# Rescheduling of the attention value products and output copies inside the per-step order, with the step count of the output-projection loop

A Trainium2 kernel in Tile, reviewed for correctness before it was run.

## The reference

~~~python
import math
import jax, jax.numpy as jnp
from jax import lax
import numpy as np
D_MODEL = 1024
BATCH = 1
SEQ = 1024
DEPTH = 2
N_MIXERS = 2
CONV_WIDTH = 3
HEAD_DIM = 64
N_Q_HEADS = D_MODEL // HEAD_DIM
N_KV_HEADS = 4
GROUP = N_Q_HEADS // N_KV_HEADS
WINDOW = 128
BLOCK = 128
D_FF = ((8 * D_MODEL // 3 + 255) // 256) * 256
QKV_WIDTH = (N_Q_HEADS + 2 * N_KV_HEADS) * HEAD_DIM
N_CONV_LAYERS = (DEPTH + 1) // 2
N_ATTN_LAYERS = DEPTH // 2
EPS = 1e-6
kernel_name = "hybrid_shortconv_swa_sink_alibi_swiglu"
def rmsnorm(x, gain):
    xf = x.astype(jnp.float32)
    r = lax.rsqrt(jnp.mean(xf * xf, axis=-1, keepdims=True) + EPS)
    return (xf * r).astype(x.dtype) * gain
def alibi_slopes():
    h = jnp.arange(1, N_Q_HEADS + 1, dtype=jnp.float32)
    return jnp.exp2(-8.0 * h / N_Q_HEADS)
def short_conv_mixer(h, w_in, conv_w, w_out):
    d = h.shape[-1]
    bcx = h @ w_in
    b_gate, c_gate, xv = jnp.split(bcx, 3, axis=-1)
    u = b_gate * xv
    y = lax.conv_general_dilated(
        u, conv_w[:, None, :].astype(u.dtype),
        window_strides=(1,), padding=[(CONV_WIDTH - 1, 0)],
        dimension_numbers=('NWC', 'WIO', 'NWC'), feature_group_count=d)
    return (c_gate * y) @ w_out
def swa_sink_attention(h, w_qkv, q_gain, k_gain, sinks, w_o):
    bsz, s, _ = h.shape
    nb = s // BLOCK
    qkv = h @ w_qkv
    q_end = N_Q_HEADS * HEAD_DIM
    k_end = q_end + N_KV_HEADS * HEAD_DIM
    q = qkv[..., :q_end].reshape(bsz, s, N_KV_HEADS, GROUP, HEAD_DIM)
    k = qkv[..., q_end:k_end].reshape(bsz, s, N_KV_HEADS, HEAD_DIM)
    v = qkv[..., k_end:].reshape(bsz, s, N_KV_HEADS, HEAD_DIM)
    q = rmsnorm(q, q_gain)
    k = rmsnorm(k, k_gain)
    qb = q.reshape(bsz, nb, BLOCK, N_KV_HEADS, GROUP, HEAD_DIM)
    def band(t):
        tp = jnp.pad(t, ((0, 0), (BLOCK, 0), (0, 0), (0, 0)))
        tb = tp.reshape(bsz, nb + 1, BLOCK, N_KV_HEADS, HEAD_DIM)
        return jnp.concatenate([tb[:, :-1], tb[:, 1:]], axis=2)
    kw = band(k)
    vw = band(v)
    scale = 1.0 / math.sqrt(HEAD_DIM)
    scores = jnp.einsum('bnqkgd,bnskd->bnkgqs', qb, kw).astype(jnp.float32) * scale
    qi = jnp.arange(BLOCK)[:, None]
    kj = jnp.arange(2 * BLOCK)[None, :]
    dist = qi + BLOCK - kj
    key_pos = (jnp.arange(nb) * BLOCK - BLOCK)[:, None, None] + kj[None]
    mask = (dist >= 0)[None] & (dist < WINDOW)[None] & (key_pos >= 0)
    slopes = alibi_slopes().reshape(N_KV_HEADS, GROUP)
    alibi = -slopes[:, :, None, None] * dist.astype(jnp.float32)[None, None]
    scores = scores + alibi[None, None]
    scores = jnp.where(mask[None, :, None, None], scores, -jnp.inf)
    sink = sinks.astype(jnp.float32).reshape(N_KV_HEADS, GROUP)
    sink_col = jnp.broadcast_to(sink[None, None, :, :, None, None],
                                scores.shape[:-1] + (1,))
    logits = jnp.concatenate([scores, sink_col], axis=-1)
    p = jax.nn.softmax(logits, axis=-1)[..., :-1]
    out = jnp.einsum('bnkgqs,bnskd->bnqkgd', p.astype(vw.dtype), vw)
    out = out.reshape(bsz, s, N_Q_HEADS * HEAD_DIM)
    return out @ w_o
def swiglu_ffn(h, w_gate_up, w_down):
    gu = h @ w_gate_up
    g, u = jnp.split(gu, 2, axis=-1)
    return (jax.nn.silu(g) * u) @ w_down
def setup_inputs(seed: int = 0) -> dict:
    key = jax.random.key(seed)
    ks = jax.random.split(key, 14)
    f32 = jnp.float32
    d = D_MODEL
    def w(k, shape, fan_in):
        return jax.random.normal(k, shape, f32) * (fan_in ** -0.5)
    return {
        "x": jax.random.normal(ks[0], (BATCH, SEQ, d), f32),
        "conv_w_in": w(ks[1], (N_CONV_LAYERS, d, 3 * d), d),
        "conv_w": w(ks[2], (N_CONV_LAYERS, CONV_WIDTH, d), CONV_WIDTH),
        "conv_w_out": w(ks[3], (N_CONV_LAYERS, d, d), d),
        "attn_w_qkv": w(ks[4], (N_ATTN_LAYERS, d, QKV_WIDTH), d),
        "attn_q_gain": 1.0 + 0.05 * jax.random.normal(ks[5], (N_ATTN_LAYERS, HEAD_DIM), f32),
        "attn_k_gain": 1.0 + 0.05 * jax.random.normal(ks[6], (N_ATTN_LAYERS, HEAD_DIM), f32),
        "attn_sinks": 0.5 * jax.random.normal(ks[7], (N_ATTN_LAYERS, N_Q_HEADS), f32),
        "attn_w_o": w(ks[8], (N_ATTN_LAYERS, N_Q_HEADS * HEAD_DIM, d), N_Q_HEADS * HEAD_DIM),
        "norm_mixer": 1.0 + 0.05 * jax.random.normal(ks[9], (DEPTH, d), f32),
        "norm_ffn": 1.0 + 0.05 * jax.random.normal(ks[10], (DEPTH, d), f32),
        "ffn_w_gate_up": w(ks[11], (DEPTH, d, 2 * D_FF), d),
        "ffn_w_down": w(ks[12], (DEPTH, D_FF, d), D_FF),
    }
def reference(x, conv_w_in, conv_w, conv_w_out, attn_w_qkv, attn_q_gain, attn_k_gain,
              attn_sinks, attn_w_o, norm_mixer, norm_ffn, ffn_w_gate_up, ffn_w_down):
    for i in range(DEPTH):
        h = rmsnorm(x, norm_mixer[i])
        j = i // N_MIXERS
        if i % N_MIXERS == 0:
            mix = short_conv_mixer(h, conv_w_in[j], conv_w[j], conv_w_out[j])
        else:
            mix = swa_sink_attention(h, attn_w_qkv[j], attn_q_gain[j], attn_k_gain[j],
                                     attn_sinks[j], attn_w_o[j])
        x = x + mix
        h = rmsnorm(x, norm_ffn[i])
        x = x + swiglu_ffn(h, ffn_w_gate_up[i], ffn_w_down[i])
    return x
_drawn_inputs = setup_inputs
def setup_inputs(seed=0):
    import zlib
    import numpy as np
    out = dict(_drawn_inputs(seed))
    spreads = {}
    factors = {'attn_q_gain': 6.288, 'attn_k_gain': 6.275, 'attn_sinks': 200.0}
    for name, (base, spread) in spreads.items():
        noise = np.random.default_rng([zlib.crc32(name.encode()), seed]).standard_normal(out[name].shape)
        drawn = base * np.exp(spread * noise) if base else spread * noise
        out[name] = __import__('jax').numpy.asarray(drawn.astype(out[name].dtype))
    for name, factor in factors.items():
        out[name] = (out[name] * factor).astype(out[name].dtype)
    return out
~~~

## The kernel before

This version failed with a data race:

~~~text
PsumBankConflict: PSUM bank conflict (core 0): PE WRITE(acc_1195_8419) and the earlier PE WRITE(acc_1195_8419) both use PSUM bank 3, partitions 0-31, and nothing orders them: the earlier instruction is PE instruction #4729 and engine PE is only synchronized with PE instructions through #4718. PSUM collision: two Tensor Engine matmuls from different row tiles (stationary operands at SBUF partitions 0 and 64, tiling mode 64x128) write the same PSUM bank quadrant (partitions 0-127 and 0-127) without ordering. The PE array runs different row tiles of one tiling mode concurrently; on trn2 this is NRT error 1004 (PSUM_COLLISION) at 4 or more fp32 columns per matmul and silently wrong sums at 1-2 columns. Order the two with a semaphore wait, or put them on different banks. (neuron-cc's scheduler fences such pairs, in a pass concourse does not run; Tile serializes the accesses to each PSUM bank.)
Prior Instruction I-8702 :  PE Matmult out=[dt.float32@acc_1195_8419_set:[[512, 128], [1, 256]]] in=[dt.float32r@G1_1225_8635_set+256:[[768, 64], [1, 256]], dt.float32r@A4_1181_8312_set+512:[[2048, 64], [1, 128]]] start_tensor_calc=False stop_tensor_calc=True tile_size=(64, 128) tile_position=(0, 0) 
[cut]
~~~

Parts that the change does not touch are left out, as marked.

~~~python
import heapq
from collections import deque
from contextlib import ExitStack
from types import SimpleNamespace
import concourse.bass as bass
import concourse.tile as tile
from concourse import mybir
from concourse._compat import with_exitstack
F32 = mybir.dt.float32
F32R = mybir.dt.float32r
AF = mybir.ActivationFunctionType
ALU = mybir.AluOpType
P = 128
D = 1024
T = 1024
NK = D // P
NB = T // P
HD = 64
NH = 16
DFF = 2816
NF = DFF // P
NCONV = 3
EPS = 1e-6
MASKED = -1e30
NKV = 4
HEADS = list(range(NH))
SLOPES = [2.0 ** (-8.0 * (h + 1) / NH) for h in HEADS]
C_GAIN = 0
C_CONV = C_GAIN + 4 * NK
C_SINK = C_CONV + NCONV * NK
C_QG = C_SINK + NK
C_KG = C_QG + 1
C_INVS = C_KG + 1
C_NEGS = C_INVS + NH
C_ONES = C_NEGS + NK
C_HALF = C_ONES + 1
C_ID = C_HALF + 2
C_DIST = C_ID + P
SUB = P // 2
KEYS = 3 * SUB
C_END = C_DIST + KEYS
LAG = 6
QUERY_ORDER = (0, 5, 2, 6, 1, 3, 4)
KEY_ORDER = (0, 1, 5, 2, 6, 3, 4)
KEYS_AS_PAIR = 4
STREAMED = (5, 2, 3, 4)
ORDER = "SPTMEDkoPHLVOPK"
EARLY = 4
REST = 2
WARM = 9
KINDS = 7
SUMS = {2: 3, 3: 0, 5: 2, 6: 1}
GROUP = 4
HALF = T // 2
RING = 8
PAIRS = NF // 2
SLOTS = (PAIRS + 1) // 2
MM = 0.2265
LEAD = 13.0
@with_exitstack
def trunk_kernel(ctx: ExitStack, tc: tile.TileContext, xT, small, w_in, w_out, w_q, w_v, w_o, w_gu, w_dn, out):
    nc = tc.nc
    sb = ctx.enter_context(tc.tile_pool(name="sb", bufs=1))
    pm = ctx.enter_context(tc.tile_pool(name="pm", bufs=1, space=bass.MemoryType.PSUM))
    dve, act, pool, pe = nc.vector, nc.scalar, nc.gpsimd, nc.tensor
    uid = [0]
    def slot(tag, shape=(P, D), dtype=F32, bufs=1):
        uid[0] += 1
        return sb.tile(list(shape), dtype, tag=tag, name=f"{tag}_{uid[0]}", bufs=bufs)
    def pair_slot(tag):
        return slot(tag, (P, 2, D), F32R)
    def bank(tag):
        uid[0] += 1
        return pm.tile([P, 512], F32, tag=tag, name=f"{tag}_{uid[0]}", bufs=4 if tag == "acc" else 1)
    def plain(ap):
        return ap.bitcast(F32)
    class Weights:
        def __init__(self, tags=None):
            self.tags = tags
            self.raw = slot(tags[0]) if tags else slot("WR", bufs=2)
            self.hi = self.lo = None
        def alloc(self):
            if self.tags:
                self.hi, self.lo = (slot(t, dtype=F32R) for t in self.tags[1:])
                return
            self.hi = slot("WH", dtype=F32R, bufs=2)
            self.lo = slot("WL", dtype=F32R, bufs=2)
        def load(self, src, k0, n):
            c = slice(k0 * P, (k0 + n) * P)
            nc.sync.dma_start(self.raw[:, c].rearrange("p (k c) -> p k c", c=P), src)
        def load_pairs(self, src, k0, n):
            c = slice(k0 * P, (k0 + n) * P)
            p = slice(k0 // 2 * P, (k0 + n + 1) // 2 * P)
            nc.sync.dma_start(
                self.raw[:, c].rearrange("p (k e c) -> p e k c", e=min(n, 2), c=P),
                src[:, k0 % 2 if n == 1 else 0 : k0 % 2 + 1 if n == 1 else 2, p].rearrange("p e (k c) -> p e k c", c=P),
            )
        def split(self, k0, n, hi_eng, lo_eng):
            c = slice(k0 * P, (k0 + n) * P)
            if self.hi is None:
                self.alloc()
            if hi_eng is act:
                act.copy(self.hi[:, c], self.raw[:, c])
            else:
                hi_eng.tensor_copy(self.hi[:, c], self.raw[:, c])
            lo_eng.tensor_tensor(self.lo[:, c], self.raw[:, c], plain(self.hi)[:, c], ALU.subtract)
    def load_w(src, n, hi_eng=act, lo_eng=dve):
        w = Weights()
        w.load(src, 0, n)
        w.split(0, n, hi_eng, lo_eng)
        return w
    SPARE = ("P0", "P1")
    class Acc:
        def __init__(self, tags=("acc", "acc")):
            self.parts = [(bank(tags[h]), slice(h * 512, h * 512 + 512)) for h in (0, 1)]
        def half(self, h):
            return self.parts[h][0]
    def product_step(ps, w, xs, k, first, last):
        wh = w.hi[:, k * P : (k + 1) * P]
        wl = w.lo[:, k * P : (k + 1) * P]
        for j in (0, 1):
            for h in (0, 1):
                c = slice(h * 512, h * 512 + 512)
                pe.matmul(ps.half(h), wh, xs[:, j, c], start=first and j == 0, stop=False)
            yield
        for h in (0, 1):
            c = slice(h * 512, h * 512 + 512)
            pe.matmul(ps.half(h), wl, xs[:, 0, c], start=False, stop=last)
        yield
    def product(ps, w, operands, n=None):
        n = n or len(operands)
        for k in range(n):
            yield from product_step(ps, w, operands[k], k, k == 0, k == n - 1)
# ... lines 134 to 149 left out
    X = [slot(f"X{k}") for k in range(NK)]
# ... lines 151 to 227 left out
    def issue_behind(op, other, reason):
        info = mybir.DependencyInfo(mybir.DependencyClass.NoSync, mybir.DependencyReason.DATA)
        tc.add_manual_dep(op.ins, other.ins.name, info, reason=reason)
    def conv_layer(follow):
# ... lines 232 to 256 left out
        for k in range(NK):
# ... lines 258 to 261 left out
            if k == 4:
                nc.sync.dma_start(cst[:, C_SINK:], small[:, C_SINK:])
            if k < 2 or k % 2 == 0:
                n = 1 if k < 2 else 2
                for w in (wb, wx, wc):
# ... lines 267 to 279 left out
        for k in (NK - 2, NK - 1):
            for ps, w in ((ps_b, wb), (ps_x, wx), (ps_c, wc)):
                line.work(6, run, product_step(ps, w, xs[k], k, False, k == NK - 1))
        rows = [None, None]
        r = {}
# ... lines 285 to 387 left out
        for _ in range(3 * NK):
            line.work(2, next, c1)
        keep("c1", ps_c1, "G9", line.end + 0.05)
        Y = {}
# ... lines 392 to 412 left out
        def unit_product(u, k, tag, direct):
            kind, j = plan_[u]
            name = {0: "a", 1: "b1", 2: "a", 3: "a", 4: "a", 5: "b", 6: "b" if direct else "b6"}[k]
            get = bank_at(u, name, tag)
            start = k in (0, 1, 5) or k == 6 and not direct
            ops_of = lambda: B[k]
            w1, w2 = sources(u)
# ... lines 420 to 423 left out
            else:
# ... lines 425 to 428 left out
                }
                ring_granule(4, ops_of, 0, get, start, True, raw_of=raw_of.get(k) or (lambda: units[u, "s", k]))
            t = line.end
            def sa(i):
# ... lines 433 to 538 left out
        R = {}
# ... lines 540 to 573 left out
        C_OF = {0: (0, 0), 1: (0, 0), 2: (0, 1), 3: (1, 1), 4: (1, 0), 5: (1, 1), 6: (0, 1)}
# ... lines 575 to 579 left out
        def out_product(u, k):
            srcs = {0: w_out[2 * u][:, 0], 1: w_out[2 * u][:, 1], 4: w_out[2 * u + 1][:, 1]}
            src = srcs[k] if k in srcs else out_sums[SUMS[k], u][:, 0 : 4 * P]
            name = {1: "d1", 5: "e", 6: "e"}.get(k, "d")
            tag = "acc" if k in (0, 2, 3, 4) else f"P{u % 2}" if k == 1 or u < 2 else "acc"
            get = bank_at(("out", u), name, tag)
            ring_granule(4, lambda: Z[k], 0, get, k in (0, 1, 5), True, src=src, lead=19.0 if k == 6 else LEAD)
# ... lines 587 to 690 left out
    class Line:
# ... lines 692 to 696 left out
        def at(self, t, f, *args):
            self.n += 1
            heapq.heappush(self.heap, (t, self.n, f, args))
        def work(self, n, f, *args):
            self.parts.append((self.end, f, args))
            self.end += n * MM
# ... lines 703 to 770 left out
    def scheme(line, ring_tags, before=None):
# ... lines 772 to 805 left out
        def granule_work(it, n, ops_of, j, bank_of, start, stop):
            for e in range(n):
                def three(e=e):
# ... lines 809 to 815 left out
                    pe.matmul(ps, w[:, 1, c], x[:, 0, :], start=False, stop=last, skip_group_check=True)
                line.work(3, three)
        def ring_granule(n, ops_of, j, bank_of, start, stop, src=None, raw_of=None, room=None, split=True, lo_eng=dve, lead=LEAD):
            it = {}
# ... lines 820 to 823 left out
            if split:
                split_granule(it, raw_of, n, room or ring_room, t - lead, lo_eng)
            granule_work(it, n, ops_of, j, bank_of, start, stop)
            if split and room is None:
# ... lines 828 to 847 left out
    def operands_of(line, slots):
        B = {k: [] for k in range(KINDS)}
# ... lines 850 to 861 left out
    def channel_mixer(layer, next_stage, src_of, operands, raw_tags, extra_tags, keep_tags, slots, begin_with=(), first_w=None, line=None, lead_in=None, before=None, follow=None):
        line = line or Line()
        at = line.at
        for t, f in begin_with:
# ... lines 866 to 875 left out
        def tail_weights(h, m, t):
            it = {}
            c = slice(0, n_op * P)
            if keep_tags is None:
# ... lines 880 to 889 left out
                return lambda: (it["w"].hi, it["w"].lo)
            if h == 0 and m in (first_w or ()):
                kept[m] = first_w[m]
            elif h == 0:
# ... lines 894 to 906 left out
        def tail_part(h, m, ks):
# ... lines 908 to 911 left out
            for k in ks:
                def three(k=k):
# ... lines 914 to 919 left out
                    pe.matmul(ps, lo[:, kc], xs[:, 0, c], start=False, stop=k == n_op - 1, skip_group_check=True)
                line.work(3, three)
        begun = set()
        def tail_item(h, m, k0=0):
# ... lines 924 to 1083 left out
        H = {}
        def silu(x):
            state["silu"] = act.activation(x, x, AF.Silu)
        def unit_product(u, k, tag, direct):
            other = whole and not direct
            name = {0: "a", 1: "b1", 2: "a", 3: "a", 4: "a", 5: "b", 6: "b6" if other else "b"}[k]
            get = bank_at(u, name, tag)
            start = k in (0, 1, 5) or other and k == 6
            ops_of = lambda: B[k]
            if u < GROUP:
                srcs = {0: w_gu[layer, u][:, 0], 1: w_gu[layer, u][:, 1], 4: w_gu[layer, NF + u][:, 1]}
                if k < 3 and not whole or k == 0:
                    it = early[k, u]
                    granule_work(it, 4, ops_of, 0, get, start, True)
# ... lines 1098 to 1102 left out
            else:
# ... lines 1104 to 1107 left out
                }
                ring_granule(4, ops_of, 0, get, start, True, raw_of=raw_of.get(k) or (lambda: units[u, "s", k]))
            t = line.end
            e = {}
# ... lines 1112 to 1167 left out
            if k == (4 if other else 6):
                if u % 2:
# ... lines 1170 to 1180 left out
                    def stores():
                        nc.gpsimd.dma_start(dst[6, q], H[u][:, hi_half])
                        nc.gpsimd.dma_start(dst[2:4, q].rearrange("k p c -> p k c"), tt["a"])
                        nc.gpsimd.dma_start(dst[4:6, q].rearrange("k p c -> p k c"), tt["b"])
                    d = 3.0 if u == 1 or other else -1.0
                    at(t + 5.6 - d, f)
                    at(t + 9.2 - d, g)
                    at(t + 11.0 - d, stores)
        def bank_tag(u, k):
            return "acc" if k in (0, 2, 3, 4) else f"P{u % 2}" if k == 1 or u < 2 else "acc"
        for k in (0, 1, 6, 5, 2, 3, 4) if whole else (0, 1, 2, 3, 4, 5, 6):
            for u in range(GROUP):
# ... lines 1193 to 1216 left out
        HB = {k: {} for k in range(KINDS)}
# ... lines 1218 to 1332 left out
        for g in range(3):
            for u in range(0 if g else 2, GROUP):
                down_product(u, 0, [g])
        assert abs(line.end - begin - GROUP * down) < 1e-3
        for k in range(1, KINDS):
            if k == KINDS - 1 and next_stage is not None:
# ... lines 1339 to 1346 left out
        E = mybir.EngineType
# ... lines 1348 to 1351 left out
    def attention_layer():
# ... lines 1353 to 1488 left out
        def keys_and_values():
# ... lines 1490 to 1523 left out
            def part(g, e, i):
# ... lines 1525 to 1527 left out
                raw = key_raw[g]
                rows, rest = (slice(x * HD, (x + 1) * HD) for x in (e, 1 - e))
                if i == 0:
                    act.copy(hi[rows, e, :], raw[rows, :])
                elif i == 1:
                    dve.tensor_copy(hi[rest, e, :], raw[rows, :])
                elif i == 2:
                    eng = dve if (g, e) == (0, 0) else pool
                    eng.tensor_tensor(lo[rows, e, :], raw[rows, :], plain(hi[rows, e, :]), ALU.subtract)
                else:
                    act.copy(lo[rest, e, :], plain(lo[rows, e, :]))
            it["part"] = part
            def project_values(q):
                def f():
                    it["v", q] = project_v(q)
                line.work(51, f)
            project_values(0)
            line.work(4, mean)
            at(line.end + 0.05, token_rows)
            project_values(1)
            operand_sums(3, ("G8", "G10", "G9", "G11"), line.end + 0.1)
            first_pairs()
        Q = {}
        O = {}
        sums = {}
        least = {}
        S = {}
        PT = {}
        parts = {}
        PV = {}
# ... lines 1558 to 1641 left out
        def first_pairs():
# ... lines 1643 to 1675 left out
            def stats_work(g):
                line.work(4, stats, g)
                t = line.end
                at(t + 0.1, log, g)
# ... lines 1680 to 1683 left out
            def rows_work(g, q):
                line.work(2, rows, g, q)
                at(line.end + 0.05, scale, g, q)
            first = keep_q(0, lambda: raw_of_even(0), steps=True)
            for j in range(n_first):
                begins[j] = line.end
                u, k = seq[j]
                for p in range(NK // 2):
                    line.work(3, of_product, j, p)
                    if p == 1 and j == 7:
                        rows_work(0, 0)
# ... lines 1695 to 1698 left out
                    if (j, p) in ((11, 3), (12, 0), (12, 1), (12, 2)):
                        line.work(1, first.stats, {(11, 3): 4, (12, 0): 6, (12, 1): 0, (12, 2): 2}[j, p], 2)
                    if (j, p) == (12, 2):
                        for d, f in ((0.1, first.mean), (0.5, first.guess), (0.9, first.newton), (1.2, first.wide0), (2.9, first.wide1)):
                            at(line.end + d, f)
                    if p == 1 and j == 13:
                        line.work(2, first.rows0)
                t = line.end
                finish(u, k, lambda f, t=t: at(t + 0.05, f))
# ... lines 1708 to 1738 left out
            at(begins[13] + 0.1, score_buffers)
            pos["free"] = "P3"
            t = line.end
            at(t - 0.5, first.hi0)
# ... lines 1743 to 1752 left out
        def keep_q(i, raw_of, side=None, later=0, steps=False):
# ... lines 1754 to 1760 left out
            def stats_of(b0=0, n=NB):
                if "st" not in t:
                    t["st"] = bank(pos["free"])
                for b in range(b0, b0 + n, 2):
                    head_stats(t["st"], t["side"][b // 4][:, b % 4 * P : (b % 4 + 2) * P], b, 2)
# ... lines 1766 to 1782 left out
            def part_lo(h, e, eng=pool):
                rows, rest = halves(e)
                q = Q[i][h]
                eng.tensor_tensor(q[rest, :, e, :], raw_half(h, rows), plain(q)[rows, :, e, :], ALU.subtract)
            rows_of = lambda h: scale_rows(t["raw"], t["side"][h], h, bank(pos["free"]))
            wide_of = lambda h: spread(pool, t["side"][h], t["y"][:, 4 * h : 4 * h + 4, :])
            if steps:
# ... lines 1790 to 1830 left out
        def key_blocks(b):
            return [1] if b == 0 else [0, 1]
        def sub_keys(b, sub):
            s = 2 * b + sub
            k0 = max(s - 2, 0) * SUB
            return k0, (s + 1) * SUB - k0
        def scores(i, b):
            hi, lo = kz[i // 4]
            g = i // 2 % 2
            ps = bank("P0").rearrange("p (e c) -> p e c", e=2)
            for sub in (0, 1):
                k0, n = sub_keys(b, sub)
                kc = slice(k0, k0 + n)
                q = Q[i][b // 4][:, (2 * b + sub) % 8].rearrange("p e q -> p (e q)")
                pe.matmul(ps[:, sub, 0:n], q, hi[:, g, kc], start=True, stop=False)
                pe.matmul(ps[:, sub, 0:n], q, lo[:, g, kc], start=False, stop=True)
            S[i, b] = {"ps": ps}
        def maxima(i, b):
# ... lines 1849 to 1852 left out
            u["s"], u["live"], u["mx"] = s, [], []
            for sub in (0, 1):
                _, n = sub_keys(b, sub)
                end = (1 + sub) * KEYS
                live = s[:, end - n : end]
                mx = least[i // 2, b // 4][:, (2 * b + sub) % 8, i % 2 : i % 2 + 1]
                dve.tensor_tensor_reduce(
                    live,
                    u["ps"][:, sub, 0:n],
                    dist[:, KEYS - n :],
                    cst[:, C_NEGS + i : C_NEGS + i + 1],
# ... lines 1864 to 1870 left out
        def exponents(i, b):
            u = S[i, b]
            if i % 2 == 0 and b % 4 == 0:
                sums[i // 2, b // 4] = slot("den", (P, 8, 2), bufs=3)
            for sub in (0, 1):
                live = u["live"][sub]
                den = sums[i // 2, b // 4][:, (2 * b + sub) % 8, i % 2 : i % 2 + 1]
                act.activation(live, live, AF.Exp, bias=u["mx"][sub], scale=-1.0, accum_out=den)
        def turn(i, b):
            u = S.pop((i, b))
            own, pos["free"] = ("P1", "P3") if i % 2 else ("P3", "P1")
            ps = bank(own)
            for blk in range(b == 0, 3):
# ... lines 1884 to 1896 left out
        def turn_lo(i, b):
            p, e = i // 2, i % 2
            f = int(b == 0)
            hi, lo = parts[p, b]
            dve.tensor_tensor(lo[:, f:, e, :], PT.pop((i, b))[:, f:3], plain(hi)[:, f:, e, :], ALU.subtract)
        def values(p, b, sub):
            if sub == 0:
                ps = pos["values"] if b % 2 and pos["values"] else bank("P2")
                PV[p, b] = ps.rearrange("p (s e c) -> p s e c", s=2, e=2)
                terms = [(b - 1, 0, slice(0, P)), (b, 1, slice(0, SUB))]
            else:
                terms = [(b, 2, slice(0, P)), (b - 1, 1, slice(SUB, P))]
            terms = [t for t in terms if t[0] >= 0]
            ps = PV[p, b][:, sub]
            todo = [(blk, k, rows, part) for blk, k, rows in terms for part in parts[p, b]]
            for n, (blk, k, rows, part) in enumerate(todo):
                vb = v[blk // 4][rows, blk % 4, p].rearrange("p l d -> p (l d)")
                pe.matmul(ps, vb, part[rows, k], start=n == 0, stop=n == len(todo) - 1)
            if b == 0 and sub == 0:
                if p < 2:
                    for h in (0, 1):
                        O[p, h] = slot(f"G{8 + 2 * p + h}", (P, 2, HALF))
                else:
                    both = slot(("A2", "XS6")[p - 2], (P, 2, 2, HALF))
                    O[p, 0], O[p, 1] = both[:, 0], both[:, 1]
        def keep_o(i, b):
            ps = PV[i // 2, b][:, :, i % 2]
            rows = slice((i % 2) * HD, (i % 2 + 1) * HD)
            o = O[i // 2, b // 4][rows, :, (b % 4) * P : (b % 4 + 1) * P].rearrange("p e (s q) -> p s e q", q=SUB)
            ps = ps.rearrange("p s (e q) -> p s e q", q=SUB)
            act.copy(o, ps[0:HD])
            dve.tensor_tensor(o, ps[HD:P], o, ALU.add)
        def divide_steps(p, h, k):
            it = {}
            def sink():
                t = least[p, h]
                tiles = sinks[:, 2 * p : 2 * p + 2]
                pool.tensor_tensor(t, t, tiles.unsqueeze(1).to_broadcast([P, 8, 2]), ALU.subtract)
                act.activation(t, t, AF.Exp)
                pool.tensor_tensor(sums[p, h], sums[p, h], t, ALU.add)
            def wide():
                d = sums[p, h]
                if k == 0:
                    dve.reciprocal(d, d)
                it["wide"] = slot("s1", (P, HALF))
                spread(pool, it["wide"], d[:, 4 * k : 4 * k + 4, :])
            def rows():
                it["ps"] = bank(pos["free"])
                turn_blocks(it["ps"], it["wide"])
            def scale():
                c = slice(k * 2 * P, (k + 1) * 2 * P)
                o = O[p, h][:, :, c].rearrange("p e (s q) -> p s e q", q=SUB)
                dve.tensor_tensor(o, o, it["ps"].rearrange("p (s e q) -> p s e q", s=4, q=SUB), ALU.mult)
            return wide, rows, scale, sink
        due = {}
        divisions = {}
        for p in range(NK // 2):
            for h in (0, 1):
                for k in (0, 1):
                    *steps, sink = divide_steps(p, h, k)
                    divisions[p, h, k] = wide, rows, scale = steps
                    n = 16 * p + (18 if p < NK // 2 - 1 else 13 + 4 * h) + 4 * h + 2 * k
                    if k == 0:
                        due.setdefault(n - 4, []).append(sink)
                    due.setdefault(n - 2, []).append(wide)
                    due.setdefault(n, []).extend([rows, scale])
        for n in due:
            due[n].sort(key=lambda f: f.__name__ == "wide")
        units = [(2 * p + e, b) for p in range(NK // 2) for b in range(NB) for e in range(2)]
        NU = len(units)
        pos = {"n": -LAG, "step": 0, "free": "P1", "piece": 0, "values": None}
        agenda = {}
        def plan(d, f):
            agenda.setdefault(pos["step"] + d, []).append(f)
        def planned_early():
            for f in agenda.pop(pos["step"] - 0.5, []):
                f()
        def planned():
            for f in agenda.pop(pos["step"], []):
                f()
            pos["step"] += 1
        def step(work, full=True):
            n = pos["n"]
            pos["n"] += full
            at = lambda d, f: f(*units[n - d]) if full and 0 <= n - d < NU else None
            def value(d):
                if full and 0 <= n - d < NU:
                    i, b = units[n - d]
                    values(i // 2, b, i % 2)
            def rest(d, e):
                if full and n % 2 == (d + e) % 2:
                    at(d, keep_o)
            pos["piece"] = 0
            def piece():
                next(work, None)
                pos["piece"] += 1
            calls = {
                "S": lambda: at(0, scores),
                "T": lambda: at(2, turn),
                "V": lambda: value(4),
                "O": lambda: rest(5, 0),
                "o": lambda: rest(5, 1),
                "M": lambda: at(0, maxima),
                "E": lambda: at(1, exponents),
                "D": lambda: [f() for f in due.pop(n, [])] if full else None,
                "H": lambda: at(2, turn_hi),
                "L": lambda: at(2, turn_lo),
                "P": piece,
                "k": planned_early,
                "K": planned,
            }
            for c in ORDER:
                calls[c]()
        o_split = {}
        def split_o(i, tag, d):
            o_split[i] = pair_slot(tag)
            for h in (0, 1):
                hi, lo = split_o_half(i, h, pool)
                plan(d + h, hi)
                plan(d + h + 0.5, lo)
        def split_o_half(i, h, lo_eng):
            hi, lo = (o_split[i][:, j, h * HALF : h * HALF + HALF] for j in (0, 1))
            raw = lambda: O[i // 2, h][:, i % 2, :]
            return (
                lambda: act.copy(hi, raw()),
                lambda: lo_eng.tensor_tensor(lo, raw(), plain(hi), ALU.subtract),
            )
        early = list(range(EARLY))
        late = list(range(EARLY, NK))
        def soon(f):
            plan(-0.5 if pos["piece"] == 0 else 0, f)
        loads = [(k, p) for u, k in seq[n_first:] if k in STREAMED for p in range(NK // 2)]
        first_rooms = {}
        used = {"n": 0}
        def room(n):
            if n >= 4 and n < 8:
                if n not in first_rooms:
                    first_rooms[n] = slot(("G8", "G10", "G11", "G9")[n - 4], (P, 2, HALF), F32R)
                return first_rooms[n]
            r = n if n < 4 else (n - 8) % 5
            return xs[2 * r][:, :, hi_half] if r < 4 else rooms["spare"]
        def load_operand(n):
            if n < len(loads):
                k, p = loads[n]
                src = q_ops[p, STREAMED.index(k)].rearrange("p (j c) -> p j c", c=HALF)
                nc.sync.dma_start(plain(room(n)), src)
        def after_use(n):
            if n < 4:
                load_operand(n + 8)
            elif n == 4:
                load_operand(12)
            elif n >= 8:
                load_operand(n + 5)
        def work_of_pairs():
            n = 0
            for j in range(n_first, len(seq)):
                u, k = seq[j]
                plan(0, lambda j=j: split_granule(j + 1, dve, pool) if j > n_first else None)
                if j > n_first:
                    load_granule(j + 2)
                for p in range(NK // 2):
                    streamed = k in STREAMED
                    x = room(used["n"]) if streamed else part_of_x(k, p)
                    steps = three(j, p, x)
                    for i in range(3):
                        next(steps)
                        n += 1
                        if i == 2 and streamed:
                            after_use(used["n"])
                            used["n"] += 1
                        if i == 2 and p == NK // 2 - 1:
                            finish(u, k, soon)
                            if k == 1:
                                keep_q(2 * u, lambda u=u: raw_of_even(u), later=1)
                            if k == 4:
                                raw, side = raw_of_odd(u)
                                keep_q(2 * u + 1, lambda raw=raw: raw, side, later=-0.5)
                        if n % 7 in (2, 4, 5, 0):
                            yield
        keys_and_values()
        yield
        E = mybir.EngineType
        with tc.manual_schedule(engines={E.PE, E.Activation, E.DVE, E.Pool, E.SP}):
            rooms["banks"] = [bank("acc") for _ in range(4)]
            pos["values"] = rooms["banks"][3]
            for n in (5, 6, 7):
                load_operand(n)
            for d, g, e in ((3, 0, 1), (5.5, 1, 0), (7, 1, 1)):
                for i, dd in enumerate((0, 0, 1.5 if g == 0 else 1, 4.5 if g == 0 else 3)):
                    plan(d + dd, lambda g=g, e=e, i=i: it["part"](g, e, i))
            keep_q(1, lambda: rooms["odd"], later=-1)
            work = work_of_pairs()
            for _ in range(NB * (NK - 2)):
                for i, n in ((0, 34), (1, 37), (2, 39), (3, 41)):
                    if pos["n"] == n:
                        split_o(i, ("A0", "XS1", "XS3", "XS5")[i], 0)
                step(work)
            run(work)
            pos["values"] = None
            j = len(seq)
            w = SimpleNamespace(hi=gran_room(j)[:, 0], lo=gran_room(j)[:, 1])
            todo = [late[0], late[1]]
            free = ["XS4", "XS7"]
            first_w = {}
            for m in range(NK):
                acc = Acc()
                work = product(acc, w, o_split, len(early))
                for k in range(len(early)):
                    if m + 1 < NK and k == 0:
                        w_next = Weights()
                        w_next.load(w_o[m + 1][:, 0 : len(early), :], 0, len(early))
                    if m == 2 and k == 0:
                        last_x_back()
                    if todo and pos["n"] >= 2 * NB * (todo[0] // 2 + 1) + 8:
                        split_o(todo.pop(0), free.pop(0), 0)
                    if m == NK - 1 and k == 0:
                        for t, tag in ((NK - 2, "XS0"), (NK - 1, "XS2")):
                            o_split[t] = pair_slot(tag)
                            for i, f in enumerate(split_o_half(t, 0, dve)):
                                plan(0.5 + i, f)
                        both = slot("WR", (P, 2, len(late) * P), bufs=2)
                        for t, tag in enumerate(("WH", "WL")):
                            raw = both[:, t]
                            nc.sync.dma_start(raw.rearrange("p (k c) -> p k c", c=P), w_o[t][:, len(early) :, :])
                            first_w[t] = {"w": slot(tag, (P, 2, len(late) * P), F32R, bufs=2)}
                            for i, f in enumerate(split_steps(first_w[t]["w"][:, 0], first_w[t]["w"][:, 1], raw)):
                                plan(1 + t + 0.5 * i, f)
                    step(work, full=(k != REST or m in (1, 2, 4, 5)) and pos["n"] < NU + 4)
                    if m + 1 < NK and k in (1, 2):
                        w_next.split(2 * (k - 1), 2, act, pool)
                run(work)
                plan(0, lambda m=m, acc=acc: add_x(m, acc))
                w = w_next
            assert pos["n"] == NU + 4 and not todo
            while agenda:
                planned_early()
                planned()
        begin_with = []
        for e in (0, 1):
            wide, rows, scale = divisions[NK // 2 - 1, 1, e]
            hi, lo = split_o_half(NK - 2 + e, 1, dve)
            begin_with += [(0.0 + 2.7 * e, wide), (2.6 + 2.5 * e, rows), (2.6 + 2.5 * e, scale), (6.5 + 1.2 * e, hi), (7.5 + 1.2 * e, lo)]
        channel_mixer(
            1,
            None,
            lambda m: w_o[m][:, len(early) :, :],
            [o_split[i] for i in late],
            begin_with=begin_with,
            first_w=first_w,
            raw_tags=("A2", "A0"),
            extra_tags=("A5", "A0"),
            keep_tags=("WH", "WL", "A1", "A3", "A4"),
            slots=(
                ("XS1", "XS3"),
                ("XS5", "XS6"),
                ("XS4", "XS7"),
                ("XS0", "XS2"),
                ("A5", "A0"),
                ("A3", "A4"),
                ("A2", "A1"),
            ),
        )
    attention = attention_layer()
    next(attention)
    conv_layer(attention.send)
    for _ in attention:
        pass
def _tiles(w):
    import numpy as np
    k, m = w.shape[0] // P, w.shape[1] // P
    return np.ascontiguousarray(w.reshape(k, P, m, P).transpose(2, 1, 0, 3))
def _pair_tiles(w):
    import numpy as np
    k, m = w.shape[0] // P, w.shape[1] // P
    t = w.reshape(k // 2, 2, P, m, P).transpose(3, 2, 1, 0, 4)
    return np.ascontiguousarray(t).reshape(m, P, 2, k // 2 * P)
def _small(inp):
    import numpy as np
    f = np.float32
    def cols(v):
        return v.reshape(-1, P).T
    c = np.zeros((P, C_END), f)
    gains = [inp["norm_mixer"][0], inp["norm_ffn"][0], inp["norm_mixer"][1], inp["norm_ffn"][1]]
    for s, g in enumerate(gains):
        c[:, C_GAIN + s * NK : C_GAIN + (s + 1) * NK] = cols(g)
    for w in range(NCONV):
        c[:, C_CONV + w * NK : C_CONV + (w + 1) * NK] = cols(inp["conv_w"][0, w])
    c[:, C_SINK : C_SINK + NK] = np.repeat(inp["attn_sinks"][0][HEADS].reshape(NK, 2).T, SUB, axis=0)
    c[:, C_QG] = np.concatenate([inp["attn_q_gain"][0]] * 2)
    c[:, C_KG] = np.concatenate([inp["attn_k_gain"][0]] * 2)
    slopes = np.array(SLOPES, np.float64)
    c[:, C_INVS : C_INVS + NH] = (1.0 / slopes).astype(f)[None, :]
    c[:, C_NEGS : C_NEGS + NK] = np.repeat((-slopes).astype(f).reshape(NK, 2).T, SUB, axis=0)
    c[:, C_ONES] = 1.0
    c[:HD, C_HALF] = 1.0
    c[HD:, C_HALF + 1] = 1.0
    c[:, C_ID : C_ID + P] = np.eye(P, dtype=f)
    d = np.arange(P)[:, None] % SUB + P - np.arange(KEYS)[None, :]
    c[:, C_DIST : C_DIST + KEYS] = np.where((d >= 0) & (d < P), -d.astype(f), f(MASKED))
    return c
def _layout(inp):
    import numpy as np
    qkv = inp["attn_w_qkv"][0]
    rows = np.arange(NH * HD).reshape(NH, HD)
    q_cols = rows[HEADS].reshape(-1)
    o_rows = rows[HEADS].reshape(NK // 2, 2, 2, HD).transpose(0, 2, 1, 3).reshape(-1)
    qk = np.concatenate([qkv[:, q_cols], qkv[:, NH * HD : NH * HD + 256]], axis=1)
    wv = qkv[:, NH * HD + 256 :]
    return {
        "xT": np.ascontiguousarray(inp["x"][0].T),
        "small": _small(inp),
        "w_in": _pair_tiles(inp["conv_w_in"][0]),
        "w_out": _pair_tiles(inp["conv_w_out"][0]),
        "w_q": _pair_tiles(qk).reshape(NK // 2 + 1, 2, P, 2, 4 * P).swapaxes(0, 1).copy(),
        "w_v": np.ascontiguousarray(wv.reshape(NK, P, 256).transpose(1, 0, 2)),
        "w_o": _tiles(inp["attn_w_o"][0][o_rows]),
        "w_gu": np.stack([_pair_tiles(w) for w in inp["ffn_w_gate_up"]]),
        "w_dn": np.stack([_pair_tiles(w) for w in inp["ffn_w_down"]]),
    }
_NAMES = ["xT", "small", "w_in", "w_out", "w_q", "w_v", "w_o", "w_gu", "w_dn"]
def kernel(**inputs):
# ... lines 2218 to 2222 left out
    args = [
        nc.dram_tensor(f"in_{n}", arrays[n].shape, mybir.dt.from_np(arrays[n].dtype), kind="ExternalInput").ap()
        for n in _NAMES
    ]
    args.append(nc.dram_tensor("out_0", (D, T), F32, kind="ExternalOutput").ap())
# ... lines 2228 to 2232 left out
~~~

## The change

The value product of a block runs in two halves of 64 queries, and these use half-height row tiles of the array at partitions 0 and 64 in one PSUM bank. The change issues the first half at the head of a step, before that step's scores. The second half goes after the scores of the next step, so the existing wait from scores to maxima to scores orders the two row tiles without an extra semaphore. The output copies move to the step of the second half, and the loop gains one full step so that the last unit drains.

~~~diff
--- before.py
+++ after.py
@@ -43,9 +43,9 @@
 QUERY_ORDER = (0, 5, 2, 6, 1, 3, 4)
 KEY_ORDER = (0, 1, 5, 2, 6, 3, 4)
 KEYS_AS_PAIR = 4
 STREAMED = (5, 2, 3, 4)
-ORDER = "SPTMEDkoPHLVOPK"
+ORDER = "vSPVTMEDkoPHLOPK"
 EARLY = 4
 REST = 2
 WARM = 9
 KINDS = 7
@@ -1978,25 +1978,26 @@
         def step(work, full=True):
             n = pos["n"]
             pos["n"] += full
             at = lambda d, f: f(*units[n - d]) if full and 0 <= n - d < NU else None
-            def value(d):
-                if full and 0 <= n - d < NU:
+            def value(d, sub):
+                if full and 0 <= n - d < NU and (n - d) % 2 == 0:
                     i, b = units[n - d]
-                    values(i // 2, b, i % 2)
+                    values(i // 2, b, sub)
             def rest(d, e):
-                if full and n % 2 == (d + e) % 2:
+                if (n - d) % 2 == e:
                     at(d, keep_o)
             pos["piece"] = 0
             def piece():
                 next(work, None)
                 pos["piece"] += 1
             calls = {
                 "S": lambda: at(0, scores),
                 "T": lambda: at(2, turn),
-                "V": lambda: value(4),
-                "O": lambda: rest(5, 0),
-                "o": lambda: rest(5, 1),
+                "v": lambda: value(5, 0),
+                "V": lambda: value(6, 1),
+                "o": lambda: rest(6, 0),
+                "O": lambda: rest(5, 1),
                 "M": lambda: at(0, maxima),
                 "E": lambda: at(1, exponents),
                 "D": lambda: [f() for f in due.pop(n, [])] if full else None,
                 "H": lambda: at(2, turn_hi),
@@ -2120,15 +2121,15 @@
                             nc.sync.dma_start(raw.rearrange("p (k c) -> p k c", c=P), w_o[t][:, len(early) :, :])
                             first_w[t] = {"w": slot(tag, (P, 2, len(late) * P), F32R, bufs=2)}
                             for i, f in enumerate(split_steps(first_w[t]["w"][:, 0], first_w[t]["w"][:, 1], raw)):
                                 plan(1 + t + 0.5 * i, f)
-                    step(work, full=(k != REST or m in (1, 2, 4, 5)) and pos["n"] < NU + 4)
+                    step(work, full=(k != REST or m in (1, 2, 4, 5, 6)) and pos["n"] < NU + 5)
                     if m + 1 < NK and k in (1, 2):
                         w_next.split(2 * (k - 1), 2, act, pool)
                 run(work)
                 plan(0, lambda m=m, acc=acc: add_x(m, acc))
                 w = w_next
-            assert pos["n"] == NU + 4 and not todo
+            assert pos["n"] == NU + 5 and not todo
             while agenda:
                 planned_early()
                 planned()
         begin_with = []
~~~

## The check

The check is the build for the chip, then a run in the instruction-level simulator with its race detector on. The run must end, and the outputs must be finite and agree with the reference within bounds. The ways it can end:

A. it passes
B. a data race: two accesses to the same memory (SBUF, PSUM or DRAM) that nothing orders, a PSUM bank conflict among them
C. a semaphore race: a wait that different increments can meet, or an increment or clear that is not ordered with a wait and can change what the wait sees
D. deadlock or hang: instructions wait on each other for ever, whether the build finds the cycle, the simulator stops, or the run times out
E. NaN or inf turns up in an output or on the way
F. wrong values: finite, but they differ from the reference by more than the check allows
G. a read of memory that was never written or still holds another tile's data, or an access out of bounds
H. the build refuses the kernel: no space, an operand or instruction that the hardware rules do not allow, or a check of the builder such as low-precision accumulation
I. the chip stops the program with an error

## The review, before the run

**Row tiles in one bank (highest risk).** For b >= 1, `values(p, b, 0)` ends with matmuls on `slice(0, SUB)`, and `values(p, b, 1)` ends with matmuls on `slice(SUB, P)`. Both halves write `PV[p, b]`, which is one bank. The Trainium skill's PSUM page says different row tiles may not access a bank at once and that software must order them. The earlier report shows that program order and intervening full-height matmuls do not count. With both halves in one bank and no explicit drain between them, PE must wait on something that follows from the first half.

With n0 the even unit, `"v": value(5, 0)` runs at step n0+5 and `"V": value(6, 1)` at step n0+6.
- In "vSPV", scores(n0+5) follow the first half on PE.
- maxima(n0+5) wait for those scores.
- scores(n0+6) take `bank("P0")`, which has one buffer, so PE waits for maxima(n0+5).
- The second half follows.

The chain is sound while scores(n0+6) exists. The old order fits the same model: its sync point, #4718, is consistent with that step's last scores matmul, ahead of the first half.

**The drain.** `"S": lambda: at(0, scores)` issues nothing for n >= NU = 64. The loop enters the tail at n = 42. Full steps per m are 3, 4, 4, 3, 4, 4, 4, then one, so n = 63 is m=5 k=3 and n = 64 is m=6 k=0.

Unit 58 is p=3, b=5. Its first half is at step 63 and its second at step 64. `pos["values"]` is None by then, so both use P2. PE work between them:
- scores(63) wait for maxima(62), which saw PE only through step 62.
- turn(61) waits for exponents(61), issued in step 62, and for P1's readers from step 61.
- `rows` of division (3,0,1) waits for P3's readers of step 62 and a Pool tile from step 61.
- No product piece is left in step 63, since eight yields are spent by k=2.
- The first piece of m=6 waits for accumulators freed around step 60 and weights split after step 61.
- `values(3, 5, 1)` reads parts finished by step 61, and its bank is already held.

None of these waits descends from the first half at step 63. The tile-64 matmuls at step 64 are therefore unordered against the tile-0 matmuls in P2. Steps 65/66 and 67/68 also lack the scores wait.

**Bank reuse across blocks.** In the tail both copies of a block run in step n0+6 after V, and the next first half takes P2 at n0+7. It waits for those reads. Safe.

**Switch of `pos["values"]`.** The last odd block before n = 42 is unit 34, with V and copies at step 40. Safe.

**Part buffers.** V at n0+6 precedes H of block b+2 in the same step, so two buffers suffice. Allocation lines are not shown.

**Copies and counts.** Units 62 and 63 are copied at n = 68. Full steps 42 to 68 number 27, ending at m=7 k=0, and the assert holds. Non-full steps copy nothing because `at` tests `full`.

**b = 0.** Each half has one term, with only one half-height tile. Safe.

**Numerics, second doubt.** For (3,1,0) the due value is 48+17+4 = 69, so `wide` is due at 67, a full step. `begin_with` appears to call the same `wide` again, and `dve.reciprocal(d, d)` works in place. The last divisions would then multiply by the denominator. This would appear only in the final comparison, after the race.

Least trust: the three drain pairs, beginning with V at n = 64.

Chances: A 6%, B 80%, C 1%, D 2%, E 2%, F 6%, G 2%, H 1%, I 0%.

Forecast: B.

## The result

The version failed with a data race.

~~~text
PsumBankConflict: PSUM bank conflict (core 0): PE WRITE(P2_1560_10885) and the earlier PE WRITE(P2_1560_10885) both use PSUM bank 7, partitions 0-31, and nothing orders them: the earlier instruction is PE instruction #5798 and engine PE is only synchronized with PE instructions through #5790. PSUM collision: two Tensor Engine matmuls from different row tiles (stationary operands at SBUF partitions 0 and 64, tiling mode 64x128) write the same PSUM bank quadrant (partitions 0-127 and 0-127) without ordering. The PE array runs different row tiles of one tiling mode concurrently; on trn2 this is NRT error 1004 (PSUM_COLLISION) at 4 or more fp32 columns per matmul and silently wrong sums at 1-2 columns. Order the two with a semaphore wait, or put them on different banks. (neuron-cc's scheduler fences such pairs, in a pass concourse does not run; Tile serializes the accesses to each PSUM bank.)
Prior Instruction I-10889 :  PE Matmult out=[dt.float32@P2_1560_10885_set:[[512, 128], [1, 256]]] in=[dt.float32r@G1_1548_10805_set+256:[[768, 64], [1, 256]], dt.float32r@A5_1191_8404_set+896:[[2048, 64], [1, 128]]] start_tensor_calc=False stop_tensor_calc=True tile_size=(64, 128) tile_position=(0, 0) 
Current Instruction I-10925 :  PE Matmult out=[dt.float32@P2_1560_10885_set+256:[[512, 128], [1, 256]]] in=[dt.float32r@G9_1547_10804_set+49408:[[768, 64], [1, 256]], dt.float32r@A5_1191_8404_set+131456:[[2048, 64], [1, 128]]] start_tensor_calc=False stop_tensor_calc=False tile_size=(64, 128) tile_position=(64, 0) 
  Fil
~~~

## The repair

A later version passed the same check. Against the failing version:

~~~diff
--- before.py
+++ after.py
@@ -1900,38 +1900,42 @@
             hi, lo = parts[p, b]
             dve.tensor_tensor(lo[:, f:, e, :], PT.pop((i, b))[:, f:3], plain(hi)[:, f:, e, :], ALU.subtract)
         def values(p, b, sub):
             if sub == 0:
                 ps = pos["values"] if b % 2 and pos["values"] else bank("P2")
                 PV[p, b] = ps.rearrange("p (s e c) -> p s e c", s=2, e=2)
                 terms = [(b - 1, 0, slice(0, P)), (b, 1, slice(0, SUB))]
             else:
                 terms = [(b, 2, slice(0, P)), (b - 1, 1, slice(SUB, P))]
+                if pos["n"] > NU:
+                    PV[p, b, 1] = bank("P0").rearrange("p (s e c) -> p s e c", s=2, e=2)
             terms = [t for t in terms if t[0] >= 0]
-            ps = PV[p, b][:, sub]
+            ps = PV.get((p, b, sub), PV[p, b])[:, sub]
             todo = [(blk, k, rows, part) for blk, k, rows in terms for part in parts[p, b]]
             for n, (blk, k, rows, part) in enumerate(todo):
                 vb = v[blk // 4][rows, blk % 4, p].rearrange("p l d -> p (l d)")
                 pe.matmul(ps, vb, part[rows, k], start=n == 0, stop=n == len(todo) - 1)
             if b == 0 and sub == 0:
                 if p < 2:
                     for h in (0, 1):
                         O[p, h] = slot(f"G{8 + 2 * p + h}", (P, 2, HALF))
                 else:
                     both = slot(("A2", "XS6")[p - 2], (P, 2, 2, HALF))
                     O[p, 0], O[p, 1] = both[:, 0], both[:, 1]
         def keep_o(i, b):
-            ps = PV[i // 2, b][:, :, i % 2]
             rows = slice((i % 2) * HD, (i % 2 + 1) * HD)
             o = O[i // 2, b // 4][rows, :, (b % 4) * P : (b % 4 + 1) * P].rearrange("p e (s q) -> p s e q", q=SUB)
-            ps = ps.rearrange("p s (e q) -> p s e q", q=SUB)
-            act.copy(o, ps[0:HD])
-            dve.tensor_tensor(o, ps[HD:P], o, ALU.add)
+            own = PV.get((i // 2, b, 1))
+            for s in (slice(0, 2),) if own is None else (slice(0, 1), slice(1, 2)):
+                ps = own if own is not None and s.start else PV[i // 2, b]
+                ps = ps[:, s, i % 2].rearrange("p s (e q) -> p s e q", q=SUB)
+                act.copy(o[:, s], ps[0:HD])
+                dve.tensor_tensor(o[:, s], ps[HD:P], o[:, s], ALU.add)
         def divide_steps(p, h, k):
             it = {}
             def sink():
                 t = least[p, h]
                 tiles = sinks[:, 2 * p : 2 * p + 2]
                 pool.tensor_tensor(t, t, tiles.unsqueeze(1).to_broadcast([P, 8, 2]), ALU.subtract)
                 act.activation(t, t, AF.Exp)
                 pool.tensor_tensor(sums[p, h], sums[p, h], t, ALU.add)
             def wide():
@@ -1949,19 +1953,19 @@
                 dve.tensor_tensor(o, o, it["ps"].rearrange("p (s e q) -> p s e q", s=4, q=SUB), ALU.mult)
             return wide, rows, scale, sink
         due = {}
         divisions = {}
         for p in range(NK // 2):
             for h in (0, 1):
                 for k in (0, 1):
                     *steps, sink = divide_steps(p, h, k)
                     divisions[p, h, k] = wide, rows, scale = steps
-                    n = 16 * p + (18 if p < NK // 2 - 1 else 13 + 4 * h) + 4 * h + 2 * k
+                    n = 16 * p + (18 + 4 * h if p < NK // 2 - 1 else 13 + 10 * h) + 2 * k
                     if k == 0:
                         due.setdefault(n - 4, []).append(sink)
                     due.setdefault(n - 2, []).append(wide)
                     due.setdefault(n, []).extend([rows, scale])
         for n in due:
             due[n].sort(key=lambda f: f.__name__ == "wide")
         units = [(2 * p + e, b) for p in range(NK // 2) for b in range(NB) for e in range(2)]
         NU = len(units)
         pos = {"n": -LAG, "step": 0, "free": "P1", "piece": 0, "values": None}
~~~

## Which parts matter

Each of these was run through the same check:

- only the part of the repair at lines 1909 to 1910 (from `terms = [t for t in terms if t[0] >= 0]`) of the failing version: read memory that it had not written, or went out of bounds ("RuntimeError: Attempt to read data for psum tensor P2_1560_10885 (id: 356) accessed memory that's potentially conflicting with /   - P2_1549_10814 (line 74, id: 350)")
- only the part of the repair at lines 1923 to 1928 (from `ps = PV[i // 2, b][:, :, i % 2]`) of the failing version: failed with a data race, as before
- only the part of the repair at lines 1958 to 1958 (from `n = 16 * p + (18 if p < NK // 2 - 1 else 13 + 4 * h) + 4 * h + 2 * k`) of the failing version: failed with a data race, as before
- the repair without its part at lines 1909 to 1910 (from `terms = [t for t in terms if t[0] >= 0]`) of the failing version: failed with a data race, as before
- the repair without its part at lines 1923 to 1928 (from `ps = PV[i // 2, b][:, :, i % 2]`) of the failing version: read memory that it had not written, or went out of bounds ("RuntimeError: Attempt to read data for psum tensor P2_1560_10885 (id: 356) accessed memory that's potentially conflicting with /   - P2_1549_10814 (line 74, id: 350)")
- the repair without its part at lines 1958 to 1958 (from `n = 16 * p + (18 if p < NK // 2 - 1 else 13 + 4 * h) + 4 * h + 2 * k`) of the failing version: gave wrong values ("output 0 (1, 1024, 1024): relative error 7.263e-02 (under 2e-2 is asked for); farthest at (0, 974, 196): 5.449310779571533 for 2.421546220779419")

## Why

**The fault.** The change keeps both halves of a value product in one bank. It relies on the wait chain scores → maxima → next scores to order the two row tiles. With n0 the even unit of a block, `"v": lambda: value(5, 0)` runs at step n0+5 and `"V": lambda: value(6, 1)` at step n0+6. The order string has `vSPV`, so scores(n0+6) stand between the halves. Those scores retake `bank("P0")`, so PE waits for maxima(n0+5), which read scores issued after the first half.

The chain breaks when the scores run out. `at(0, scores)` issues nothing once n >= NU = 64. Unit 58 is pair 3, block 5, so its first half falls in step 63 and its second in step 64. No scores and no maxima exist in step 64. PE is left with waits that began before the first half.

**The message fits.** The earlier matmul reads partitions 0–63 of the value tile at offset 896 = 512 + 3·128, which suits pair 3 and a block equal to 1 mod 4. The current one starts at 131456 = 64·2048 + 384, which suits pair 3, the block before, and partition 64. These are the last term of half 0 and the last term of half 1. PE is synchronized only through #5790, and the earlier matmul is #5798.

Offsets alone allow block 1 or 5. The run with only lines 1909–1910 decides it: its bad read names the same `P2_1560_10885`, and that part alters only blocks whose second half comes at `pos["n"] > NU`. Since `pos["n"]` is already incremented inside the step, that means n >= 64.

**What removes the race.** From step 64 the second half goes to a bank of its own, `PV[p, b, 1] = bank("P0")`, which scores no longer use. `keep_o` then copies each half from its own bank. This is a cure: the two row tiles no longer share a bank.

The runs show that the two parts belong together:
- Without the bank change, the race remains.
- With the bank change but the old `keep_o`, the copy reads the second half's columns of P2. This tile never wrote them, so they still belong to an earlier P2 tile.

The repaired version leaves blocks whose second half comes before step 64 in one bank and passes. So the halves are ordered there, by the code through the scores chain.

**A second, separate fault.** Line 1958 has nothing to do with the race; alone it leaves the race, and the repair without it gives wrong values. For (p, h, k) = (3, 1, 0) the old formula gives 48 + 13 + 4 + 4 = 69, so `wide` is due at 67, a full step. `begin_with` then calls the same `wide`, and its `dve.reciprocal(d, d)` inverts the sums back. The new formula gives 71 and puts `wide` at 69, past the last full step, 68. For all other p and h the values are unchanged.

The reported position 974 lies in the second half of the sequence, as this predicts. By the same count the old loop, whose last full step was 67, also ran `wide` twice, so this fault seems older than the change.

**Not settled.** No run shows whether blocks 6 and 7 would have raced after block 5; the printed code shows no wait that would order their halves. The double reciprocal is read from the code, not printed by a tool.

## On a chip

The Trainium skill's PSUM page reports that two TensorE writes from different row tiles of one tiling mode into one bank and quadrant raise error 1004 at four or more fp32 columns, and these matmuls write 256. So the fault can do harm on a chip if the two overlap in time. Nothing shown measures whether they would, with other matmuls issued between them. The double reciprocal would give wrong values on a chip too, judging by the code.

## The review in hindsight

The review was right in letter, mechanism and place. The step that decided it was to ask where the ordering chain ends: "`"S": lambda: at(0, scores)` issues nothing for n >= NU = 64." It then counted the full steps, found unit 58 split over steps 63 and 64, and checked each remaining PE wait for one that descends from the first half. The tool's tile and the repair's `pos["n"] > NU` agree with that count.

Its second doubt also held. It saw `wide` due at 67 and again in `begin_with`, and said the damage would show only in the final comparison, after the race. The repair without line 1958 failed with wrong values. A small gap is that it did not note that the earlier loop, ending at 67, would have run `wide` twice as well. One item in its list of waits is also miscounted: `product` over four operands yields twelve times and each step has three `P`, so three pieces are still issued in step 63. The reported race shows that they brought no wait that orders the halves, so the conclusion stands.

## What to carry to other kernels

When a schedule orders two accesses through work that happens to stand between them, check the last trips, where that work is no longer issued. Here a chain through scores held for every earlier block and failed at the first drain step. When a product moves to another bank, move its readers with it, or they may read an earlier tile's bytes. When a loop's end and a table of due steps meet, count which entries still run and whether later code runs them again, above all for in-place operations such as a reciprocal.
